# A change to a kernel

A Trainium2 kernel in Tile. Each change is traced through the code before it is run; then its result is given, and at the end why.

## The inputs

From the reference program:

~~~python
D_MODEL = 1024
BATCH = 1
SEQ = 1024
DEPTH = 1
HG_HEADS = 4
HG_DK = 128
HG_DV = 128
HG_CHUNK = 64
HG_QK_WIDTH = HG_HEADS * HG_DK
HG_V_WIDTH = HG_HEADS * HG_DV
ATT_Q_HEADS = 8
ATT_KV_HEADS = 2
ATT_GROUP = ATT_Q_HEADS // ATT_KV_HEADS
ATT_HEAD_DIM = 64
ATT_Q_WIDTH = ATT_Q_HEADS * ATT_HEAD_DIM
ATT_KV_WIDTH = ATT_KV_HEADS * ATT_HEAD_DIM
WINDOW = 128
ATT_BLOCK = 128
PROJ_SIZES = (HG_QK_WIDTH, HG_QK_WIDTH, HG_V_WIDTH, HG_V_WIDTH,
              ATT_Q_WIDTH, ATT_KV_WIDTH, ATT_KV_WIDTH, D_MODEL, D_MODEL)
PROJ_WIDTH = sum(PROJ_SIZES)
N_GROUPS = 4
EXPERTS_PER_GROUP = 8
N_EXPERTS = N_GROUPS * EXPERTS_PER_GROUP
TOP_K_IN_GROUP = 2
D_EXPERT = 512
MOE_BLOCK = 256
DN_ALPHA = (2.0 * DEPTH) ** 0.25
DN_BETA = (8.0 * DEPTH) ** -0.25
LN_EPS = 1e-5
RMS_EPS = 1e-6
NEG_INF = -1e30
kernel_name = "hybrid_hgrn2_swa_hiermoe_deepnorm"
_drawn_inputs = setup_inputs
def setup_inputs(seed: int = 0) -> dict:
    key = jax.random.key(seed)
    ks = jax.random.split(key, 20)
    n = jax.random.normal
    f32 = jnp.float32
    L = DEPTH
    return {
        "x": n(ks[0], (BATCH, SEQ, D_MODEL), f32),
        "lb_logits": 0.1 * n(ks[1], (DEPTH + 1, HG_QK_WIDTH), f32),
        "w_in": n(ks[2], (L, D_MODEL, PROJ_WIDTH), f32) * D_MODEL ** -0.5,
        "hg_norm_w": 1.0 + 0.02 * n(ks[3], (L, HG_DV), f32),
        "sinks": 0.5 * n(ks[4], (L, ATT_Q_HEADS), f32),
        "w_branch_a": n(ks[5], (L, HG_V_WIDTH, D_MODEL), f32) * HG_V_WIDTH ** -0.5,
        "w_branch_b": n(ks[6], (L, ATT_Q_WIDTH, D_MODEL), f32) * ATT_Q_WIDTH ** -0.5,
        "w_out": n(ks[7], (L, D_MODEL, D_MODEL), f32) * (D_MODEL ** -0.5 * DN_BETA),
        "ln1_g": 1.0 + 0.02 * n(ks[8], (L, D_MODEL), f32),
        "ln1_b": 0.02 * n(ks[9], (L, D_MODEL), f32),
        "router_group_w": n(ks[10], (L, D_MODEL, N_GROUPS), f32) * D_MODEL ** -0.5,
        "router_group_b": 0.01 * n(ks[11], (L, N_GROUPS), f32),
        "router_expert_w": n(ks[12], (L, D_MODEL, N_EXPERTS), f32) * D_MODEL ** -0.5,
        "router_expert_b": 0.01 * n(ks[13], (L, N_EXPERTS), f32),
        "w_exp_gate": n(ks[14], (L, N_EXPERTS, D_MODEL, D_EXPERT), f32) * D_MODEL ** -0.5,
        "w_exp_up": n(ks[15], (L, N_EXPERTS, D_MODEL, D_EXPERT), f32) * D_MODEL ** -0.5,
        "w_exp_down": n(ks[16], (L, N_EXPERTS, D_EXPERT, D_MODEL), f32) * (D_EXPERT ** -0.5 * DN_BETA),
        "ln2_g": 1.0 + 0.02 * n(ks[17], (L, D_MODEL), f32),
        "ln2_b": 0.02 * n(ks[18], (L, D_MODEL), f32),
    }
def setup_inputs(seed=0):
    import zlib
    import numpy as np
    out = dict(_drawn_inputs(seed))
    spreads = {}
    factors = {'lb_logits': 7.395,
     'hg_norm_w': 22.478,
     'sinks': 19.7,
     'router_group_b': 25.445,
     'router_expert_b': 5.706,
     'ln2_g': 8.265,
     'ln2_b': 8.349}
    for name, (base, spread) in spreads.items():
        noise = np.random.default_rng([zlib.crc32(name.encode()), seed]).standard_normal(out[name].shape)
        drawn = base * np.exp(spread * noise) if base else spread * noise
        out[name] = __import__('jax').numpy.asarray(drawn.astype(out[name].dtype))
    for name, factor in factors.items():
        out[name] = (out[name] * factor).astype(out[name].dtype)
    return out
~~~

## The kernel

This version passes the check below. Parts that the changes do not touch are left out, as marked.

~~~python
import numpy as np
import concourse.bass as bass
import concourse.tile as tile
from concourse import mybir
F32 = mybir.dt.float32
F32R = mybir.dt.float32r
I32 = mybir.dt.int32
AF = mybir.ActivationFunctionType
ALU = mybir.AluOpType
AX = mybir.AxisListType
PSUM = bass.MemoryType.PSUM
DRAM = bass.MemoryType.DRAM
T = 1024
D = 1024
NE = 32
ALPHA = 2.0 ** 0.25
LN_EPS = 1e-5
RMS_EPS = 1e-6
NEG = -1e30
FAR = 2048.0
LAST = (7, 15, 23, 31)
ORDER = tuple(e for e in range(NE) if e not in LAST) + LAST
LEVELS = (64, 32, 16, 8, 4, 2, 1)
def constants():
    r = np.arange(128)[:, None]
    c = np.arange(128)[None, :]
    parts = {}
    parts["ident"] = (r == c)
    parts["le"] = (r <= c)
    parts["lt"] = (r < c)
    parts["gt"] = (r > c)
    parts["ones"] = np.ones((128, 128))
    parts["slot"] = np.tile(np.arange(128)[None, :], (128, 1))
    parts["low"] = np.tile(np.arange(32)[None, :] - 64, (128, 1))
    parts["group"] = np.tile(np.arange(32)[None, :] // 8 - 64, (128, 1))
    parts["tok"] = np.arange(8)[None, :] * 128 + r - FAR
    for h in LEVELS[2:]:
        parts[f"lev{h}"] = (r // (2 * h) == c // (2 * h)) & (r % (2 * h) < h) & (c % (2 * h) >= h)
    slope = 2.0 ** -(np.arange(8) + 1.0)
    dist = np.mod(r - c, 128)
    parts["alibi"] = np.concatenate([-slope[2 * i + par] * dist for par in range(2) for i in range(4)], axis=1)
    where, at, arrays = {}, 0, []
    for k, a in parts.items():
        a = np.asarray(a, np.float32)
        where[k] = (at, at + a.shape[1])
        at += a.shape[1]
        arrays.append(a)
    return np.ascontiguousarray(np.concatenate(arrays, axis=1)), where
CONST, WHERE = constants()
NCORE = WHERE["tok"][1]
class Builder:
    S2 = {"ob", "as", "aph", "apl", "ach", "acl", "oT", "hq", "hk", "hl", "hv", "hg", "hkd", "hkT", "hqb", "hst", "hE", "hS", "hsq", "ho",
          "rxT", "rlT", "hh", "hth", "htl"}
    NQ = 18
    NX = 9
    NRAW = 14
    LA = 3
    def __init__(self, tc, aps):
        self.tc, self.nc, self.a = tc, tc.nc, aps
        self.pairs = {}
    def tile(self, shape, dt, tag, bufs, name=None):
        name = name or tag
        if tag in self.S2:
            tag, bufs = "s2", self.n2
        pool = self.base if tag in ("q8", "st2", "base") else self.sb
        if tag == "base":
            tag = name
        return pool.tile(list(shape), dt, name=name, tag=tag, bufs=bufs)
    def q8(self, shape, dt=F32, name="q8"):
        return self.tile(shape, dt, "q8", self.NQ, name)
    def q4(self, shape, pair, dt=F32):
        if pair in self.pairs:
            t = self.pairs.pop(pair)[:, 1024:2048]
        else:
            t = self.pairs[pair] = self.q8([128, 2048], dt, str(pair[0]))
            t = t[:, 0:1024]
        return self.shaped(t, shape)
    @staticmethod
    def shaped(t, shape):
        if len(shape) == 2:
            return t
        names = "abc"[:len(shape) - 1]
        return t.rearrange("p (%s) -> p %s" % (" ".join(names), " ".join(names)), **{n: k for n, k in zip(names, shape[1:])})
    def st2(self, shape=(128, 512)):
        return self.tile(shape, F32, "st2", 4)
    def bank(self, tag, shape=(128, 512)):
        return self.ps.tile(list(shape), F32, name=tag, tag=tag, bufs=self.banks[tag])
    def split(self, hi, lo, src, eng=None):
        self.nc.scalar.copy(hi, src)
        (eng or self.nc.vector).tensor_sub(lo, src, hi.bitcast(F32))
    def halved(self, src, eng=None):
        hi, lo = self.parts(src.shape)
        self.split(hi, lo, src, eng)
        return hi, lo
    def parts(self, shape):
        t = self.q8([128, 2048], F32R, "hl")
        return self.shaped(t[:, 0:1024], shape), self.shaped(t[:, 1024:2048], shape)
    def mm3(self, out, lh, ll, rh, rl, start, stop):
        mm = self.nc.tensor.matmul
        mm(out, lh, rh, start=start, stop=False)
        mm(out, lh, rl, start=False, stop=False)
        mm(out, ll, rh, start=False, stop=stop)
    def c(self, name):
        lo, hi = WHERE[name]
        return self.const[:, lo:hi]
    def warm(self, n):
        if n:
            ps = self.bank("mm")
            for _ in range(n):
                self.nc.tensor.matmul(ps[:, 0:128], self.c("ident"), self.c("ident"), start=True, stop=True)
    WARM = {63: 11, 65: 5, 66: 14, 67: 5}
    def pe_order(self):
        return self.tc.manual_schedule(engines={mybir.EngineType.PE})
    def all_order(self):
        e = mybir.EngineType
        return self.tc.manual_schedule(engines={e.PE, e.Activation, e.DVE, e.Pool, e.SP})
    def x4(self, shape=(128, D), dt=F32, name="x4"):
        return self.tile(shape, dt, "x4", self.NX, name)
    def setup(self):
        nc, a = self.nc, self.a
        nc.scalar.preload_act_table_set("natural_log_exp_and_others")
        self.const = self.tile([128, NCORE], F32, "base", 1, "const")
        self.mhalf = self.tile([128, 8], F32, "base", 1, "mhalf")
        nc.vector.memset(self.mhalf, -0.5)
        dr = self.dr
        self.x1d = dr.tile([T, D], F32, name="x1d")
        self.zd = dr.tile([T, D], F32, name="zd")
        self.oad = dr.tile([4, 128, T], F32, name="oad")
        self.obd = dr.tile([4, 128, T], F32, name="obd")
        self.gated = dr.tile([16, 128, T], F32, name="gated")
        self.hq = dr.tile([128, 4, T], F32, name="hqd")
        self.hk = dr.tile([128, 4, T], F32, name="hkd")
        self.hl = dr.tile([128, 4, T], F32, name="hld")
        self.hv = dr.tile([T, 512], F32, name="hvd")
        self.hg = dr.tile([T, 512], F32, name="hgd")
        self.tab = dr.tile([128, 64], F32, name="tab")
    def setup_more(self):
        nc, a = self.nc, self.a
        nc.sync.dma_start(self.const, a["const"][:, 0:NCORE])
        lo, hi = WHERE["alibi"]
        self.alibi = self.tile([128, hi - lo], F32, "alibi", 1)
        nc.sync.dma_start(self.alibi, a["const"][:, lo:hi])
        self.sink = self.tile([128, 8], F32, "sink", 1)
        nc.sync.dma_start(self.sink, a["sinks"].partition_broadcast(128))
        self.negc = self.tile([128, 1], F32, "negc", 1)
        nc.vector.memset(self.negc, NEG)
    def load_x(self, half, j):
        raw = self.q4([128, 2, 512], ("xr", half, j // 2))
        self.nc.sync.dma_start(raw, self.a["xt"][half, j])
        return raw
    def split_x(self, half, raws):
        self.xh.append([])
        self.xl.append([])
        for raw in raws:
            h, l = self.halved(raw)
            self.xh[half].append(h)
            self.xl[half].append(l)
            yield
    def xT(self, k, t0, n):
        half, o = t0 // 512, t0 % 512
        return self.xh[half][k // 2][:, k % 2, o:o + n], self.xl[half][k // 2][:, k % 2, o:o + n]
    def wload(self, c0):
        return [self.wload_half(c0, q) for q in range(2)]
    def wload_half(self, c0, q):
        raw = self.q4([128, 4, 256], ("wr", c0))
        self.nc.sync.dma_start(raw, self.a["w_in"][c0 // 256, q])
        return raw
    def wsplit(self, raws):
        return [self.wsplit_half(raw) for raw in raws]
    def wsplit_half(self, raw):
        return self.halved(raw)
    def proj_T(self, w, ct, half):
        ps = self.bank("mm")
        s = slice(ct * 128, ct * 128 + 128)
        for k in range(8):
            h, l = w[k // 4]
            xh, xl = self.xT(k, half * 512, 512)
            self.mm3(ps, h[:, k % 4, s], l[:, k % 4, s], xh, xl, k == 0, k == 7)
            yield 0.64
        return ps
    def proj_t(self, w, pair):
        ps = self.bank("mm", (128, 2, 256))
        for i in range(2):
            for k in range(8):
                h, l = w[k // 4]
                xh, xl = self.xT(k, (2 * pair + i) * 128, 128)
                self.mm3(ps[:, i], xh, xl, h[:, k % 4], l[:, k % 4], k == 0, k == 7)
                yield 0.32
        return ps
    @staticmethod
    def run(gen):
        while True:
            try:
                next(gen)
            except StopIteration as e:
                return e.value
    @staticmethod
    def weave(main, filler, total, start=0.0):
        fed, t = 0.0, 0.0
        for i, fn in enumerate(main):
            while t is not None and fed < start + i * (total - start) / len(main):
                t = next(filler, None)
                fed += t or 0.0
            fn()
        while t is not None:
            t = next(filler, None)
    def att_proj(self):
# ... lines 208 to 218 left out
        self.aq = [self.q4([128, 4, 256], ("aq", i // 2)) for i in range(4)]
        def keep(ps, ch, ct, half):
            for b in range(2):
                nc.scalar.activation(self.aq[2 * half + b][:, 2 * ch + ct], ps[:, 256 * b:256 * b + 256], AF.Copy, scale=0.125)
        def query(w, ch, half):
            for ct in range(2):
                keep(self.run(self.proj_T(w, ct, half)), ch, ct, half)
        def first():
            w, xs = [], self.split_x(0, x0)
            gens = [self.proj_T(w, ct, 0) for ct in range(2)]
# ... lines 229 to 239 left out
        for _ in self.split_x(1, x1):
# ... lines 241 to 247 left out
        self.av = self.tile([128, 8, 2, 2, 64], F32R, "av", 1)
        self.ksh = self.tile([128, 2, 2, 128], F32R, "ksh", 1)
        self.ksl = self.tile([128, 2, 2, 128], F32R, "ksl", 1)
# ... lines 251 to 265 left out
    def attention(self):
        nc = self.nc
        lo, hi = slice(0, 64), slice(64, 128)
        V = {}
        def prep(n):
            o = (n % 2) * 128
            q = self.aq[n // 2]
            qs = self.tile([128, 2, 4, 128], F32R, "aqs", 2)
# ... lines 274 to 285 left out
        def scores(n, g):
# ... lines 287 to 293 left out
            s = self.tile([128, 4, 128], F32, "as", 2)
# ... lines 295 to 305 left out
            m = self.tile([128, 4], F32, "am", 2)
            nc.vector.tensor_reduce(m, s, axis=AX.X, op=ALU.max)
            nc.vector.tensor_tensor(m, m, self.sink[:, g::2], op=ALU.max)
            sk = self.tile([128, 4], F32, "ask", 2)
            nc.vector.tensor_sub(sk, self.sink[:, g::2], m)
            nm = self.tile([128, 4], F32, "anm", 2)
            nc.vector.tensor_scalar(nm, m, -1.0, None, op0=ALU.mult)
            nc.scalar.activation(sk, sk, AF.Exp)
            den = self.tile([128, 4], F32, "ad", 2)
# ... lines 315 to 320 left out
        def turn(n, g):
# ... lines 322 to 325 left out
            parts = [self.tile([128, 4, 128], F32R, nm, 2) for nm in ("aph", "apl")]
            self.split(*parts, pt)
            V["p", n, g] = [(n, parts)]
            if n:
                le, gt = (self.c(nm)[:, None, :].to_broadcast([128, 4, 128]) for nm in ("le", "gt"))
                own = [self.tile([128, 4, 128], F32R, nm, 2) for nm in ("ach", "acl")]
# ... lines 332 to 335 left out
        def values(n, g):
# ... lines 337 to 342 left out
            if g == 0:
                V["o", n] = self.tile([128, 4, 128], F32, "oT", 3)
            o = V["o", n][hi if g else lo]
            low = self.tile([128, 4, 128], F32, "ob", 2)[lo]
# ... lines 347 to 358 left out
    def out_T(self, src, dst, n, tag):
        nc = self.nc
        ps = self.bank(tag, (128, 4, 128))
        for k in range(4):
            nc.tensor.transpose(ps[:, k], src[:, k * 128:k * 128 + 128], self.c("ident"))
        t = self.tile([128, 4, 128], F32, "oT", 3)
        nc.scalar.copy(t, ps)
        self.store_T(t, dst, n)
    def store_T(self, t, dst, n):
        self.nc.sync.dma_start(dst.rearrange("k p t -> p k t")[:, :, n * 128:n * 128 + 128], t)
    def hg_consts(self):
        nc, a = self.nc, self.a
        l = self.tile([128, 2, 4], F32, "lbl", 1)
        nc.sync.dma_start(l, a["lb"].rearrange("n (h p) -> p n h", p=128))
        m = self.tile([128, 4], F32, "lbm", 1)
# ... lines 374 to 378 left out
        self.lb = self.tile([128, 4], F32, "lb", 1)
        self.om = self.tile([128, 4], F32, "om", 1)
        nc.vector.tensor_mul(self.lb, l[:, 0], m)
        nc.vector.tensor_scalar(self.om, self.lb, -1.0, 1.0, op0=ALU.mult, op1=ALU.add)
        self.nw = self.tile([128, 128], F32, "base", 1, "nw")
# ... lines 384 to 400 left out
    def token_rows(self, d, pair, c0):
        return d.rearrange("(n p) c -> p n c", p=128)[:, 2 * pair:2 * pair + 2, c0:c0 + 256]
    def forget(self, c0, w):
        nc = self.nc
        for half in range(2):
            for ct in range(2):
                hd = (c0 - 512) // 128 + ct
                ts = slice(half * 512, half * 512 + 512)
                ps = yield from self.proj_T(w, ct, half)
                e = self.st2()
                nc.scalar.activation(e, ps, AF.Exp, scale=-1.0)
                nc.scalar.activation(e, e, AF.Ln, bias=1.0)
                nc.scalar.activation(e, e, AF.Exp, scale=-1.0)
                nc.vector.tensor_scalar(e, e, self.om[:, hd:hd + 1], self.lb[:, hd:hd + 1], op0=ALU.mult, op1=ALU.add)
                lf = self.st2()
                nc.scalar.activation(lf, e, AF.Ln)
                nc.vector.tensor_scalar(e, e, -1.0, 1.0, op0=ALU.mult, op1=ALU.add)
                nc.sync.dma_start(self.hk[:, hd, ts], e)
                nc.sync.dma_start(self.hl[:, hd, ts], lf)
    def query(self, c0, w):
        for half in range(2):
            for ct in range(2):
                ps = yield from self.proj_T(w, ct, half)
                e = self.silu(ps, (128, 512))
                self.nc.sync.dma_start(self.hq[:, c0 // 128 + ct, half * 512:half * 512 + 512], e)
    def value(self, c0, w):
        for pair in range(4):
            ps = yield from self.proj_t(w, pair)
            e = self.st2((128, 2, 256))
            self.nc.scalar.copy(e, ps)
            self.nc.sync.dma_start(self.token_rows(self.hv, pair, c0 - 1024), e)
    def gate(self, c0, w):
        for pair in range(4):
            ps = yield from self.proj_t(w, pair)
            e = self.silu(ps, (128, 2, 256))
            ev = e.rearrange("p i (h v) -> p (i h) v", v=128)
            self.nc.vector.tensor_mul(ev, ev, self.nw[:, None, :].to_broadcast([128, 4, 128]))
            self.nc.sync.dma_start(self.token_rows(self.hg, pair, c0 - 1536), e)
    def branch_gate(self, c0, w):
        nc = self.nc
        for ct in range(2):
            for half in range(2):
                ps = yield from self.proj_T(w, ct, half)
                e = self.st2()
                nc.scalar.activation(e, ps, AF.Tanh, scale=0.5)
                nc.vector.tensor_scalar(e, e, 0.5, 0.5, op0=ALU.mult, op1=ALU.add)
                nc.sync.dma_start(self.gated[(c0 - 2816) // 128 + ct, :, half * 512:half * 512 + 512], e)
    def silu(self, ps, shape):
        nc = self.nc
        e = self.st2(shape)
        nc.scalar.activation(e, ps, AF.Tanh, scale=0.5)
        nc.vector.tensor_scalar(e, e, 0.5, 0.5, op0=ALU.mult, op1=ALU.add)
        nc.vector.tensor_mul(e, e, ps)
        return e
    def hgrn(self):
        nc = self.nc
        mm = nc.tensor.matmul
        V = {}
        lo, hi = WHERE[f"lev{LEVELS[2]}"][0], WHERE["lev1"][1]
        lev = self.tile([128, hi - lo], F32, "lev", 1)
        nc.sync.dma_start(lev, self.a["const"][:, lo:hi])
        def mask(name):
            m = self.c("ident") if name == 0 else lev[:, WHERE[f"lev{name}"][0] - lo:WHERE[f"lev{name}"][1] - lo]
            return m.bitcast(I32)[:, None, :].to_broadcast([128, 4, 128])
        def load(n):
            t0 = slice(n * 128, n * 128 + 128)
            for nm, src in (("hl", self.hl[:, :, t0]), ("hk", self.hk[:, :, t0]), ("hq", self.hq[:, :, t0]),
                            ("hv", self.hv[t0].rearrange("p (h k) -> p h k", h=4)),
                            ("hg", self.hg[t0].rearrange("p (h k) -> p h k", h=4))):
                V[nm, n] = self.tile([128, 4, 128], F32, nm, 2)
                nc.sync.dma_start(V[nm, n], src)
        def prep_diag(n):
            V["st", n] = self.tile([128, 4, 128], F32, "hst", 1)
            nc.gpsimd.memset(V["st", n], 0.0)
        def diag(n):
            pp = self.bank("pb", (128, 4, 128))
            for hd in range(4):
                mm(pp[:, hd], V["hk", n][:, hd], V["hq", n][:, hd], start=True, stop=True)
            nc.vector.copy_predicated(V["st", n], mask(0), pp)
        def prep_level(n, h):
            q, kT, b = V["hq", n], V["hk", n], V["hl", n]
            ns = 4 * (64 // h)
            def view(t):
                return t.rearrange("p h (s two x) -> p (h s) two x", two=2, x=h)
            e = self.tile([128, 4, 128], F32, "hE", 2)
            ev, bv, qv, kv = view(e), view(b), view(q), view(kT)
            ref = bv[:, :, 0, h - 1:h].to_broadcast([128, ns, h])
            nc.scalar.activation(ev[:, :, 1], bv[:, :, 1], AF.Exp)
            if h > 1:
                nc.vector.tensor_sub(ev[:, :, 0], ref, bv[:, :, 0])
                nc.scalar.activation(ev[:, :, 0], ev[:, :, 0], AF.Exp)
                nc.vector.tensor_mul(ev[:, :, 0], ev[:, :, 0], kv[:, :, 0])
            else:
                nc.gpsimd.tensor_copy(ev[:, :, 0], kv[:, :, 0])
            nc.vector.tensor_mul(ev[:, :, 1], ev[:, :, 1], qv[:, :, 1])
            nc.vector.tensor_add(bv[:, :, 1], bv[:, :, 1], ref)
            V["e", n, h] = e
        def level(n, h):
            e, st = V.pop(("e", n, h)), V["st", n]
            pp = self.bank("pb", (128, 4, 128))
            for hd in range(4):
                if h == 64:
                    mm(pp[0:64, hd, 64:128], e[:, hd, 0:64], e[:, hd, 64:128], start=True, stop=True)
                elif h == 32:
                    mm(pp[0:32, hd, 32:64], e[:, hd, 0:32], e[:, hd, 32:64], start=True, stop=True)
                    mm(pp[64:96, hd, 96:128], e[:, hd, 64:96], e[:, hd, 96:128], start=True, stop=True)
                else:
                    mm(pp[:, hd], e[:, hd], e[:, hd], start=True, stop=True)
            if h == 64:
                nc.scalar.copy(st[0:64, :, 64:128], pp[0:64, :, 64:128])
            elif h == 32:
                nc.scalar.copy(st[0:32, :, 32:64], pp[0:32, :, 32:64])
                nc.scalar.copy(st[64:96, :, 96:128], pp[64:96, :, 96:128])
            else:
                nc.vector.copy_predicated(st, mask(h), pp)
        def prep_decay(n):
            b = V["hl", n]
            kdT = self.tile([128, 4, 128], F32, "hkT", 1)
            for hd in range(4):
                nc.scalar.activation(kdT[:, hd], b[:, hd], AF.Exp, scale=-1.0, bias=b[:, hd, 127:128])
            nc.vector.tensor_mul(kdT, kdT, V["hk", n])
            qb = self.tile([128, 4, 128], F32, "hqb", 1)
            nc.scalar.activation(qb, b, AF.Exp)
            ebl = self.tile([128, 4], F32, "hebl", 2)
            nc.gpsimd.tensor_copy(ebl, qb[:, :, 127])
            nc.vector.tensor_mul(qb, qb, V["hq", n])
            V["d", n] = kdT, qb, ebl
        def decay(n):
            kdT, _, _ = V["d", n]
            kp = self.bank("pb", (128, 4, 128))
            for hd in range(4):
                nc.tensor.transpose(kp[:, hd], kdT[:, hd], self.c("ident"))
            kd = self.tile([128, 4, 128], F32, "hkd", 1)
            nc.scalar.copy(kd, kp)
            V["kd", n] = kd
        def state(n):
            kd, v, ebl = V.pop(("kd", n)), V["hv", n], V["d", n][2]
            sp = self.bank("pb", (128, 4, 128))
            for hd in range(4):
                mm(sp[:, hd], kd[:, hd], v[:, hd], start=True, stop=True)
            S = self.tile([128, 4, 128], F32, "hS", 2)
            if n == 0:
                nc.scalar.copy(S, sp)
            else:
                for hd in range(4):
                    nc.vector.scalar_tensor_tensor(S[:, hd], V["S", n - 1][:, hd], ebl[:, hd:hd + 1], sp[:, hd],
                                                   op0=ALU.mult, op1=ALU.add)
            V["S", n] = S
        def output(n):
            st, v, qb, gt = V.pop(("st", n)), V["hv", n], V["d", n][1], V["hg", n]
            op = self.bank("pb", (128, 4, 128))
            for hd in range(4):
                mm(op[:, hd], st[:, hd], v[:, hd], start=True, stop=n == 0)
                if n:
                    mm(op[:, hd], qb[:, hd], V["S", n - 1][:, hd], start=False, stop=True)
            sq = self.tile([128, 4, 128], F32, "hsq", 1)
            nc.scalar.activation(sq, op, AF.Square)
            ss = self.tile([128, 4], F32, "hss", 2)
            nc.vector.tensor_reduce(ss, sq, axis=AX.X, op=ALU.add)
            self.rsqrt(ss, 1.0 / 128, RMS_EPS)
            o = self.tile([128, 4, 128], F32, "ho", 2)
            for hd in range(4):
                nc.vector.scalar_tensor_tensor(o[:, hd], op[:, hd], ss[:, hd:hd + 1], gt[:, hd], op0=ALU.mult, op1=ALU.mult)
            V["o", n] = o
        def out(n):
            self.out_T(V.pop(("o", n)).rearrange("p h d -> p (h d)"), self.oad, n, "pb")
        none = lambda: None
        groups = []
        for n in range(8):
            at = 11 * n
            groups.append((at, lambda n=n: prep_diag(n), lambda n=n: diag(n)))
            for i, h in enumerate(reversed(LEVELS)):
                pre = lambda n=n, h=h: prep_level(n, h)
                if i == 3 and n < 7:
                    pre = lambda n=n, h=h: (load(n + 1), prep_level(n, h))
                groups.append((at + 1 + i, pre, lambda n=n, h=h: level(n, h)))
            groups.append((at + 8, lambda n=n: prep_decay(n), lambda n=n: decay(n)))
# ... lines 578 to 580 left out
        groups.sort(key=lambda t: t[0])
        load(0)
        ahead = 2
        for _, pre, _ in groups[:ahead]:
            pre()
        def group(i):
            if i + ahead < len(groups):
                groups[i + ahead][1]()
            groups[i][2]()
        return [lambda i=i: group(i) for i in range(len(groups))]
    def rsqrt(self, ap, scale, eps):
        nc = self.nc
        nc.vector.tensor_scalar(ap, ap, scale, eps, op0=ALU.mult, op1=ALU.add)
        nc.gpsimd.tensor_tensor(ap, ap, self.mhalf[:, 0:ap.shape[1]], op=ALU.pow)
    def mixing_loads(self):
# ... lines 596 to 599 left out
        def load_wab(jt, when):
            raw = self.q4([128, 2, 4, 128], ("wab", jt // 2))
            for i in range(2):
                self.nc.sync.dma_start(raw[:, i], wv[i][:, :, jt * 128:jt * 128 + 128])
            self.at(2 * when, lambda: self.halves(self.wab, jt, raw), True)
        def load_o(b, half, nm, j):
            raw = self.q4([128, 2, 512], ("o", nm))
            d = self.obd if nm == "b" else self.oad
            self.nc.sync.dma_start(raw, d.rearrange("k p t -> p k t")[:, 2 * j:2 * j + 2, half * 512:half * 512 + 512])
            self.at(2 * b + 2, lambda: self.halves(self.ot, (nm, j), raw))
        def load_gates(half, jt):
            self.gates[jt] = []
            for b in range(2):
                g = self.st2()
                nc.sync.dma_start(g, self.gated[8 * b + jt, :, half * 512:half * 512 + 512])
                self.gates[jt].append(g)
        return load_wab, load_o, load_gates
    def at(self, b, fn, first=False):
        d = self.stages.setdefault(b, [])
        d.insert(0 if first else len(d), fn)
    def halves(self, dst, key, raw, eng=None):
        dst[key] = self.halved(raw, eng)
    def mixing_start(self):
        load_wab, load_o, load_gates = self.loads = self.mixing_loads()
        def first():
            for j in range(4):
                load_o(-2, 0, "ba"[j // 2], j % 2)
        def second():
            for fn in self.stages.pop(-2):
                fn()
            for jt in range(2):
                load_wab(jt, -1)
            load_gates(0, 0)
        def third():
            for fn in self.stages.pop(-2):
                fn()
            load_wab(2, 1)
        return first, second, third
    def mixing(self):
        nc = self.nc
        g1, b1 = self.x4(name="ln1_g"), self.x4(name="ln1_b")
        self.wr = self.tile([128, 8, 36], F32, "wr", 1)
        self.br = self.tile([36, 1], F32, "br", 1)
        def constants():
            for t, name in ((g1, "ln1_g"), (b1, "ln1_b")):
                nc.sync.dma_start(t, self.a[name].partition_broadcast(128))
            nc.sync.dma_start(self.wr, self.a["w_r"].rearrange("(k p) c -> p k c", p=128))
            nc.sync.dma_start(self.br, self.a["b_r"][:, None])
# ... lines 648 to 650 left out
        self.rank = self.tile([128, 8, 2], F32, "rank", 1)
        self.eid = self.tile([128, 8, 2], F32, "eid", 1)
        self.wt = self.tile([128, 8, 2], F32, "wt", 1)
        wov = self.a["w_out"].rearrange("(k p) c -> p k c", p=128)
        wo, xr, mg, u, before = {}, {}, {}, {}, {}
        wab, ot, gates, stages, halves = self.wab, self.ot, self.gates, self.stages, self.halves
        load_wab, load_o, load_gates = self.loads
        def at(d, b, fn):
            d.setdefault(b, []).append(fn)
        def load_wo(b, p):
            raw = self.q4([128, 2, 512], ("wo", p // 2))
            c, kp = p // 4, p % 4
            self.nc.sync.dma_start(raw, wov[:, 2 * kp:2 * kp + 2, c * 512:c * 512 + 512])
            self.at(2 * b + 2, lambda: halves(wo, p, raw, nc.gpsimd))
        def load_xr(i):
            xr[i] = self.x4(name="xr")
            nc.sync.dma_start(xr[i], self.a["x"][i * 128:i * 128 + 128, :])
# ... lines 668 to 680 left out
            def post():
                ga, gb = gates.pop(jt)
                nc.vector.tensor_mul(ga, ga, pss[0])
                nc.vector.tensor_mul(gb, gb, pss[1])
                nc.vector.tensor_add(ga, ga, gb)
                mh, ml = mg[jt // 2]
                self.split(mh[:, jt % 2], ml[:, jt % 2], ga)
            return post
        def project(b, i, c):
# ... lines 690 to 697 left out
            if c == 0:
                u[i] = self.x4(name="u"), self.tile([128, 2, 6], F32, "lst", 2)
            def post():
                t, st = u[i]
                cs = slice(c * 512, c * 512 + 512)
                nc.vector.scalar_tensor_tensor(t[:, cs], xr[i][:, cs], ALPHA, ps, op0=ALU.mult, op1=ALU.add)
                nc.vector.bn_stats(st[:, c], t[:, cs])
                if c == 1:
                    mv = self.stats(st, LN_EPS)
                    self.at(2 * b + 2, lambda: norm(2 * b + 2, i, t, mv), True)
            return post
        def norm(b, i, t, mv):
# ... lines 710 to 715 left out
            for n, d in enumerate(batch[1]):
# ... lines 717 to 719 left out
                elif i == batch[0][-1]:
                    self.late_stages.setdefault(b + d, []).append(fn)
        def store(i, t):
            for d in (self.x1d, self.zd):
                nc.sync.dma_start(d[i * 128:i * 128 + 128, :], t)
# ... lines 725 to 771 left out
    def stats(self, st, eps):
        mv = self.tile([128, 2], F32, "lmv", 2)
        self.nc.vector.bn_aggr(mv, st)
        self.rsqrt(mv[:, 1:2], 1.0, eps)
        return mv
    def scale(self, t, mv, g, b, c):
        stt = self.nc.vector.scalar_tensor_tensor
        cs = slice(c * 512, c * 512 + 512)
        stt(t[:, cs], t[:, cs], mv[:, 0:1], g[:, cs], op0=ALU.subtract, op1=ALU.mult)
        stt(t[:, cs], t[:, cs], mv[:, 1:2], b[:, cs], op0=ALU.mult, op1=ALU.add)
    def bcast(self, name, tag):
        t = self.x4(name=name)
        self.nc.sync.dma_start(t, self.a[name].partition_broadcast(128))
        return t
    def small(self, n, nm, bufs=1):
        return self.tile([128] + (list(n) if isinstance(n, tuple) else [n]), F32, "r" + nm, bufs)
    BATCHES = ((0, 1), (4, 5, 6, 10, 14)), ((2, 3), (4, 5, 6, 10, 14)), ((4, 5), (2, 3, 4, 6, 7)), ((6, 7), (1, 2, 2, 3, 4))
    def router(self, batch):
        nc, vec, t = self.nc, self.nc.vector, self.small
        V = {}
        low = self.c("low")
        n = len(batch)
        lT = self.tile([36, n, 128], F32, "rlT", 1)
        def turn(i, x1):
            V["xT", i] = []
            for j in range(2):
                ps = self.bank("pb", (128, 4, 128))
                for k in range(4):
                    nc.tensor.transpose(ps[:, k], x1[:, (4 * j + k) * 128:(4 * j + k + 1) * 128], self.c("ident"))
                xT = self.tile([128, 4, 128], F32, "rxT", 2)
                nc.scalar.copy(xT, ps)
                V["xT", i].append(xT)
        def logits(i, _):
            lg = self.pa[0:36, 0:128]
            for j, xT in enumerate(V.pop(("xT", i))):
                for k in range(4):
                    nc.tensor.matmul(lg, self.wr[:, 4 * j + k], xT[:, k], start=j + k == 0, stop=j == 1 and k == 3)
            nc.scalar.activation(lT[:, i - batch[0]], lg, AF.Identity, bias=self.br)
        def first_max(vals, w, nm, ix):
            mx = t((n, 1), nm + "m")
            vec.tensor_reduce(mx, vals, axis=AX.X, op=ALU.max)
            c = t((n, w), nm + "c")
            for k in range(n):
                vec.scalar_tensor_tensor(c[:, k], vals[:, k], mx[:, k], low[:, 0:w], op0=ALU.is_ge, op1=ALU.mult)
            vec.tensor_reduce(ix, c, axis=AX.X, op=ALU.min)
            return mx
# ... lines 818 to 881 left out
                    vec.tensor_scalar(at[:, k, j], self.c("slot"), self.rank[:, b0 + k, j:j + 1], None, op0=ALU.is_equal)
            V["t"] = at, pay
        def enter():
            at, pay = V["t"]
            for k in range(n):
                for j in range(2):
                    nc.tensor.matmul(self.table, at[:, k, j], pay[:, k, j].rearrange("p c e -> p (c e)"),
                                     start=batch[k] + j == 0, stop=batch[k] == 7 and j == 1)
        return turn, logits, choose, place, enter
    def slots(self):
# ... lines 892 to 895 left out
        self.gi = self.tile([128, 32], I32, "base", 1, "gi")
        self.tw = self.tile([128, 32], F32, "base", 1, "tw")
# ... lines 898 to 901 left out
        self.V = {}
# ... lines 903 to 906 left out
        mx = self.tile([128, 1], F32, "cmx", 1)
        nc.vector.tensor_reduce(mx, cn, axis=AX.X, op=ALU.max)
        self.most = self.tile([128, 1], I32, "base", 1, "cmi")
        nc.vector.tensor_copy(self.most, mx)
        self.warm(20)
    def column(self, t, e):
        x = ORDER[e]
        return t[:, x:x + 1]
    def gather(self, e):
        if e < NE:
            self.gather_rows(self.xg[e % 2], self.x1d, e)
    def gather_rows(self, to, rows, e):
        self.nc.gpsimd.indirect_dma_start(to, None, rows, bass.IndirectOffsetOnAxis(ap=self.column(self.gi, e), axis=0),
                                          bounds_check=T - 1, oob_is_err=False)
    def accumulate(self, idx, y):
        self.nc.gpsimd.indirect_dma_start(self.zd, bass.IndirectOffsetOnAxis(ap=idx, axis=0), y, None,
                                          bounds_check=T - 1, oob_is_err=False, compute_op=ALU.add)
    def first_pieces(self):
        self.pieces = []
        def gu(e):
            self.pieces.extend((e, m, kp) for m in ("w_g", "w_u") for kp in range(4))
        def d(e):
            self.pieces.extend((e, "w_d", k) for k in range(4))
        gu(0)
        for e in range(NE - 1):
            gu(e + 1)
            d(e)
        d(NE - 1)
        self.raws, self.fetched = {}, []
    def whole(self, e, m):
        return e == NE - 1 or e == NE - 2 and m != "w_d"
    def fetch(self, first=False):
        n = len(self.fetched)
        if 2 * n >= len(self.pieces) or first and n >= self.NRAW:
            return
        e, m, k = self.pieces[2 * n]
        r = self.q8([128, 2, D] if m == "w_d" else [128, 4, 512], name="er")
        ins = self.nc.sync.dma_start(r, self.a[m][ORDER[e], k // 2])
        if n >= self.DEEP:
            self.after(ins, self.fetched[n - self.DEEP])
        self.fetched.append(ins)
        self.raws[n] = r
    DEEP = 4
    def after(self, ins, other, why="order"):
        D_ = mybir.DependencyInfo(mybir.DependencyClass.Sync, mybir.DependencyReason.DATA)
        self.tc.add_manual_dep(getattr(ins, "ins", ins), getattr(other, "ins", other).name, D_, reason=why)
    def turn_x(self, e):
        nc = self.nc
        if e >= NE:
            return
        x = self.xg[e % 2]
        pss = []
        for j in range(2):
            ps = self.bank("pb", (128, 4, 128))
            for k in range(4):
                nc.tensor.transpose(ps[:, k], x[:, (4 * j + k) * 128:(4 * j + k + 1) * 128], self.c("ident"))
            pss.append(ps)
        def post():
            whole = self.whole(e, "w_g")
            xh = self.x4([128, 8, 128], F32 if whole else F32R, "xh")
            xl = None if whole else self.x4([128, 8, 128], F32R, "xl")
            for j, ps in enumerate(pss):
                if whole:
                    nc.scalar.copy(xh[:, 4 * j:4 * j + 4], ps)
                else:
                    self.split(xh[:, 4 * j:4 * j + 4], xl[:, 4 * j:4 * j + 4], ps)
            self.V["x", e] = xh, xl
            self.gather(e + 2)
        return post
    def turn_h(self, e):
        nc = self.nc
        hh = self.V.pop(("h", e))
        ps = self.bank("pb", (128, 4, 128))
        for k in range(4):
            nc.tensor.transpose(ps[:, k], hh[:, k * 128:k * 128 + 128], self.c("ident"))
        def post():
            if self.whole(e, "w_d"):
                th, tl = self.tile([128, 4, 128], F32, "hth", 2), None
                nc.scalar.copy(th, ps)
            else:
                th = self.tile([128, 4, 128], F32R, "hth", 2)
                tl = self.tile([128, 4, 128], F32R, "htl", 2)
                self.split(th, tl, ps)
            self.V["hT", e] = th, tl
        return post
    def product(self, out, xh, xl, h, l, start, stop):
        if l is None:
            self.nc.tensor.matmul(out, xh, h, start=start, stop=stop)
        else:
            self.mm3(out, xh, xl, h, l, start, stop)
    def piece(self, e, m, k):
        nc = self.nc
        part = lambda t, *i: None if t is None else t[(slice(None),) + i]
        if m == "w_d":
            th, tl = self.V["hT", e]
            if k == 0:
                self.V["d", e] = self.bank("mm"), self.bank("mm")
            if e == NE - 1:
                if k < 3:
                    return None
                todo = [(c, j) for c in range(2) for j in range(4)]
            else:
                todo = [(c, k) for c in range(2)]
            for c, j in todo:
                h, l = self.V["w", e, m, j]
                cs = slice(512 * c, 512 * c + 512)
                self.product(self.V["d", e][c], th[:, j], part(tl, j), h[:, 0, cs], part(l, 0, cs), j == 0, j == 3)
            return (lambda: self.result(e)) if k == 3 else None
        h, l = self.V.pop(("w", e, m, k))
        if k == 0:
            self.V[m, e] = self.bank("mm")
        ps = self.V[m, e]
        xh, xl = self.V["x", e]
        for i in range(2):
            self.product(ps, xh[:, 2 * k + i], part(xl, 2 * k + i), h[:, i], part(l, i), k + i == 0, k == 3 and i == 1)
        if k < 3:
            return None
        def post():
            if m == "w_g":
                hh = self.tile([128, 512], F32, "hh", 2)
                nc.scalar.activation(hh, ps, AF.Silu)
                self.V["h", e] = hh
            else:
                hh = self.V["h", e]
                nc.vector.tensor_mul(hh, hh, ps)
        return post
    def result(self, e):
        nc = self.nc
        pss = self.V.pop(("d", e))
        tw = self.column(self.tw, e)
        if e >= NE - len(LAST):
            self.finish(e, pss, tw)
            return
        y = self.x4(name="y")
        for j, ps in enumerate(pss):
            nc.scalar.activation(y[:, j * 512:j * 512 + 512], ps, AF.Copy, scale=tw)
        self.accumulate(self.column(self.gi, e), y)
    def halve(self, i):
        if i >= len(self.pieces):
            return
        raw = self.raws[i // 2]
        n = raw.shape[1] // 2
        raw = raw[:, n * (i % 2):n * (i % 2) + n]
        self.V[("w",) + self.pieces[i]] = (raw, None) if self.whole(*self.pieces[i][:2]) else self.halved(raw)
    def step(self, at, fn):
        self.steps.setdefault(int(at), []).append(fn)
    def moe(self):
        n = len(self.pieces)
        post = self.turn_x(0)
        self.warm(6)
        post()
        self.steps = {}
        def turn(i, fn):
            post = fn()
            self.step(i + 1, post)
        at = {p: i for i, p in enumerate(self.pieces)}
        turns = {3: [lambda: self.turn_x(1)]}
        for e in range(NE):
            g = at[e, "w_u", 3] + 4
            turns.setdefault(g, []).append(lambda e=e: self.turn_h(e))
            if e + 2 < NE:
                turns.setdefault(at[e, "w_d", 1], []).append(lambda e=e: self.turn_x(e + 2))
        self.final(at[NE - len(LAST) - 1, "w_d", 3])
        for i in range(n):
            self.halve(i + self.LA)
            self.now = i
            for fn in self.steps.pop(i, []):
                fn()
            for fn in turns.pop(i, []):
                turn(i, fn)
            post = self.piece(*self.pieces[i])
            if post:
                self.step(i + 1 + (i < n - 4), post)
            if i % 2:
                self.fetch()
        while self.steps:
            self.now = min(self.steps)
            for fn in self.steps.pop(self.now):
                fn()
    def final(self, first):
        nc = self.nc
        self.zs, self.zf, self.stores = [], {}, []
        def constants():
            self.g2 = self.bcast("ln2_g", "x4")
            self.b2 = self.bcast("ln2_b", "x4")
        def load(i):
            z = self.q4([128, D], ("z", i // 2))
            nc.sync.dma_start(z, self.zd[i * 128:i * 128 + 128, :])
            self.zs.append(z)
        def rows(e):
            self.zf[e] = self.q4([128, D], ("zf", e // 2))
            self.gather_rows(self.zf[e], self.zd, e)
        def sums(i):
            s = self.tile([128, 1], F32, "fs", 3)
            nc.scalar.activation(self.x4(name="w"), self.zs[i], AF.Copy, accum_out=s)
            return s
        def store(i):
            self.stores.append(nc.sync.dma_start(self.a["out"][i * 128:i * 128 + 128, :], self.zs[i]))
        self.step(first - 1, constants)
        for i in range(8):
            self.step(first + 6 + i, lambda i=i: load(i))
            self.step(first + 14 + 3 * i, lambda i=i: self.norm2(self.zs[i], sums(i), lambda: store(i)))
        for j in range(len(LAST)):
            self.step(first + 6 + j, lambda j=j: rows(NE - len(LAST) + j))
        self.stored = first + 14 + 3 * 7 + 3
    def norm2(self, z, s, then):
        nc, vec = self.nc, self.nc.vector
        m, v = self.tile([128, 1], F32, "fm", 3), self.tile([128, 1], F32, "fv", 3)
        if s.shape[1] == 2:
            vec.tensor_scalar(m, s[:, 0:1], s[:, 1:2], -1.0 / D, op0=ALU.add, op1=ALU.mult)
        else:
            vec.tensor_scalar(m, s, -1.0 / D, None, op0=ALU.mult)
        def square():
            nc.scalar.activation(self.x4(name="w"), z, AF.Square, bias=m, accum_out=v)
        def gain():
            self.rsqrt(v, 1.0 / D, LN_EPS / ALPHA ** 2)
            vec.scalar_tensor_tensor(z, z, m, self.g2, op0=ALU.add, op1=ALU.mult)
        def shift():
            vec.scalar_tensor_tensor(z, z, v, self.b2, op0=ALU.mult, op1=ALU.add)
            then()
        square()
        self.step(self.now + 1, gain)
        self.step(self.now + 2, shift)
    def finish(self, e, pss, tw):
        nc = self.nc
        z, s = self.zf[e], self.tile([128, 2], F32, "fs2", 3)
        for j, ps in enumerate(pss):
            c = slice(j * 512, j * 512 + 512)
            nc.vector.scalar_tensor_tensor(z[:, c], ps, tw, z[:, c], op0=ALU.mult, op1=ALU.add, accum_out=s[:, j:j + 1])
        def write():
            ins = nc.gpsimd.indirect_dma_start(self.a["out"], bass.IndirectOffsetOnAxis(ap=self.column(self.gi, e), axis=0), z, None,
                                               bounds_check=T - 1, oob_is_err=False)
            for other in self.stores:
                self.after(ins, other)
        self.norm2(z, s, lambda: self.step(max(self.stored, self.now), write) if self.now < self.stored else write())
    def overflow(self):
        tc, nc = self.tc, self.nc
        rv = nc.values_load(self.most[0:1, 0:1], min_val=0, max_val=T, skip_runtime_bounds_check_because="counts of T tokens")
        with tc.If(rv > 128):
            with tc.For_i(128, rv, 128):
                self.next_places()
                with tc.For_i(0, NE, 1) as e:
                    self.more(e)
    def next_places(self):
# ... lines 1151 to 1153 left out
        for i in range(8):
            for j in range(2):
# ... lines 1156 to 1161 left out
                vec.tensor_scalar(at, self.c("slot"), self.rank[:, i, j:j + 1], None, op0=ALU.is_equal)
                nc.tensor.matmul(tab, at, pay.rearrange("p c e -> p (c e)"), start=i + j == 0, stop=i == 7 and j == 1)
        out = self.small(64, "otab", 1)
        vec.tensor_scalar(out[:, 0:32], tab[:, 0:32], FAR, None, op0=ALU.add)
        vec.tensor_copy(out[:, 32:64], tab[:, 32:64])
        nc.sync.dma_start(self.tab, out)
    def more(self, e):
        nc = self.nc
        tb = self.tile([128, 2, 1], F32, "otb", 1)
        nc.sync.dma_start(tb, self.tab.rearrange("p (c e) -> p c e", c=2)[:, :, bass.ds(e, 1)])
        ix = self.tile([128, 1], I32, "oix", 1)
# ... lines 1173 to 1184 left out
        for nm in ("w_g", "w_u"):
            ps = self.bank("mm")
            for k in range(8):
                w = self.st2()
# ... lines 1189 to 1191 left out
        hh = self.tile([128, 512], F32, "hh", 2)
# ... lines 1193 to 1197 left out
        hT = self.tile([128, 4, 128], F32, "rxT", 2)
        nc.scalar.copy(hT, ps)
        y = self.x4()
        for j in range(2):
            ps = self.bank("mm")
            for k in range(4):
                w = self.st2()
                wv = self.a["w_d"][bass.ds(e, 1), k // 2].rearrange("o p i c -> (o p) i c")
                nc.sync.dma_start(w, wv[:, k % 2, j * 512:j * 512 + 512])
                nc.tensor.matmul(ps, hT[:, k], w, start=k == 0, stop=k == 3)
            nc.scalar.activation(y[:, j * 512:j * 512 + 512], ps, AF.Copy, scale=tb[:, 1])
        self.accumulate(ix, y)
    def build(self):
        pool = self.tc.tile_pool
        with pool(name="base", bufs=1) as self.base, pool(name="dr", bufs=1, space=DRAM) as self.dr:
# ... lines 1213 to 1230 left out
            with pool(name="sb3", bufs=1, reuse_waits="tile") as self.sb:
# ... lines 1232 to 1238 left out
                with pool(name="ps4", bufs=1, space=PSUM, reuse_waits="tile") as self.ps, self.all_order():
                    self.moe()
def blocks(w):
    n = 2048 // w.shape[2]
    return np.ascontiguousarray(w.reshape(NE, 2, n, 128, w.shape[2]).transpose(0, 1, 3, 2, 4))
# ... lines 1244 to 1266 left out
def kernel(**inputs):
    import concourse.bacc as bacc
    from concourse.bass_utils import run_bass_kernel_spmd as run
    nc = bacc.Bacc("TRN2", target_bir_lowering=False, num_devices=1)
    arr = arrays(inputs)
    aps = {k: nc.dram_tensor(k, v.shape, F32, kind="ExternalInput").ap() for k, v in arr.items()}
    out = nc.dram_tensor("out", (1, T, D), F32, kind="ExternalOutput").ap()
    aps["out"] = out.rearrange("b t d -> (b t) d")
    with tile.TileContext(nc) as tc:
        Builder(tc, aps).build()
    return run(nc, [arr], core_ids=[0]).results[0]["out"]
~~~

## The check

Each version is built for the chip and then run in the instruction-level simulator with its race detector on. The run must end, and the outputs must be finite and agree with the reference within bounds. A version can fail by a data race, a semaphore race, a deadlock, NaN or inf, wrong values, a read of memory that it has not written, or a refusal by the build. The simulator fills memory that was never written with NaN and refuses most reads of bytes that still belong to an earlier tile. Tile gives a tile its slot at its first write; tiles of one tag take their slots in the order in which the code first writes them, while other ready work may be reordered; a deadlock over slots is found when the kernel is built.

## Change 1, to the kernel above

~~~diff
--- before.py
+++ after.py
@@ -20,6 +20,7 @@
 FAR = 2048.0
 LAST = (7, 15, 23, 31)
 ORDER = tuple(e for e in range(NE) if e not in LAST) + LAST
+RUNS = [slice(b, b + 32) for b in range(0, 128, 32)]
 LEVELS = (64, 32, 16, 8, 4, 2, 1)
 def constants():
     r = np.arange(128)[:, None]
@@ -461,7 +462,11 @@
         nc.sync.dma_start(lev, self.a["const"][:, lo:hi])
         def mask(name):
             m = self.c("ident") if name == 0 else lev[:, WHERE[f"lev{name}"][0] - lo:WHERE[f"lev{name}"][1] - lo]
-            return m.bitcast(I32)[:, None, :].to_broadcast([128, 4, 128])
+            return m.bitcast(I32)
+        def keep(st, name, pp):
+            for b in RUNS:
+                m = mask(name)[b, b][:, None, :].to_broadcast([32, 4, 32])
+                nc.vector.copy_predicated(st[b, :, b], m, pp[b, :, b])
         def load(n):
             t0 = slice(n * 128, n * 128 + 128)
             for nm, src in (("hl", self.hl[:, :, t0]), ("hk", self.hk[:, :, t0]), ("hq", self.hq[:, :, t0]),
@@ -469,14 +474,17 @@
                             ("hg", self.hg[t0].rearrange("p (h k) -> p h k", h=4))):
                 V[nm, n] = self.tile([128, 4, 128], F32, nm, 2)
                 nc.sync.dma_start(V[nm, n], src)
+        def blocks(out, l, r):
+            for b in RUNS:
+                mm(out[b, b], l[:, b], r[:, b], start=True, stop=True)
         def prep_diag(n):
             V["st", n] = self.tile([128, 4, 128], F32, "hst", 1)
             nc.gpsimd.memset(V["st", n], 0.0)
         def diag(n):
             pp = self.bank("pb", (128, 4, 128))
             for hd in range(4):
-                mm(pp[:, hd], V["hk", n][:, hd], V["hq", n][:, hd], start=True, stop=True)
-            nc.vector.copy_predicated(V["st", n], mask(0), pp)
+                blocks(pp[:, hd], V["hk", n][:, hd], V["hq", n][:, hd])
+            keep(V["st", n], 0, pp)
         def prep_level(n, h):
             q, kT, b = V["hq", n], V["hk", n], V["hl", n]
             ns = 4 * (64 // h)
@@ -505,14 +513,14 @@
                     mm(pp[0:32, hd, 32:64], e[:, hd, 0:32], e[:, hd, 32:64], start=True, stop=True)
                     mm(pp[64:96, hd, 96:128], e[:, hd, 64:96], e[:, hd, 96:128], start=True, stop=True)
                 else:
-                    mm(pp[:, hd], e[:, hd], e[:, hd], start=True, stop=True)
+                    blocks(pp[:, hd], e[:, hd], e[:, hd])
             if h == 64:
                 nc.scalar.copy(st[0:64, :, 64:128], pp[0:64, :, 64:128])
             elif h == 32:
                 nc.scalar.copy(st[0:32, :, 32:64], pp[0:32, :, 32:64])
                 nc.scalar.copy(st[64:96, :, 96:128], pp[64:96, :, 96:128])
             else:
-                nc.vector.copy_predicated(st, mask(h), pp)
+                keep(st, h, pp)
         def prep_decay(n):
             b = V["hl", n]
             kdT = self.tile([128, 4, 128], F32, "hkT", 1)
@@ -1066,7 +1074,8 @@
             turns.setdefault(g, []).append(lambda e=e: self.turn_h(e))
             if e + 2 < NE:
                 turns.setdefault(at[e, "w_d", 1], []).append(lambda e=e: self.turn_x(e + 2))
-        self.final(at[NE - len(LAST) - 1, "w_d", 3])
+        first = at[NE - len(LAST) - 1, "w_d", 3]
+        self.final(first)
         for i in range(n):
             self.halve(i + self.LA)
             self.now = i
@@ -1077,8 +1086,9 @@
             post = self.piece(*self.pieces[i])
             if post:
                 self.step(i + 1 + (i < n - 4), post)
-            if i % 2:
-                self.fetch()
+            if i % 2 and (i > first + 1 or 2 * len(self.fetched) < first + 20):
+                for _ in range(1 if i < first + 4 else 2):
+                    self.fetch()
         while self.steps:
             self.now = min(self.steps)
             for fn in self.steps.pop(self.now):
@@ -1104,14 +1114,14 @@
             self.stores.append(nc.sync.dma_start(self.a["out"][i * 128:i * 128 + 128, :], self.zs[i]))
         self.step(first - 1, constants)
         for i in range(8):
-            self.step(first + 6 + i, lambda i=i: load(i))
-            self.step(first + 14 + 3 * i, lambda i=i: self.norm2(self.zs[i], sums(i), lambda: store(i)))
+            self.step(first + 3 + 2 * (i // 2), lambda i=i: load(i))
+            self.step(first + 18 + 2.4 * i, lambda i=i: self.step(self.now + 1, lambda s=sums(i): self.norm2(self.zs[i], s, lambda: store(i))))
         for j in range(len(LAST)):
-            self.step(first + 6 + j, lambda j=j: rows(NE - len(LAST) + j))
-        self.stored = first + 14 + 3 * 7 + 3
+            self.step(first + 4 + j, lambda j=j: rows(NE - len(LAST) + j))
+        self.stored = int(first + 18 + 2.4 * 7) + 6
     def norm2(self, z, s, then):
         nc, vec = self.nc, self.nc.vector
-        m, v = self.tile([128, 1], F32, "fm", 3), self.tile([128, 1], F32, "fv", 3)
+        m, v = self.tile([128, 1], F32, "fm", 4), self.tile([128, 1], F32, "fv", 4)
         if s.shape[1] == 2:
             vec.tensor_scalar(m, s[:, 0:1], s[:, 1:2], -1.0 / D, op0=ALU.add, op1=ALU.mult)
         else:
@@ -1124,9 +1134,8 @@
         def shift():
             vec.scalar_tensor_tensor(z, z, v, self.b2, op0=ALU.mult, op1=ALU.add)
             then()
-        square()
-        self.step(self.now + 1, gain)
-        self.step(self.now + 2, shift)
+        for n, fn in ((1, square), (2, gain), (4, shift)):
+            self.step(self.now + n, fn)
     def finish(self, e, pss, tw):
         nc = self.nc
         z, s = self.zf[e], self.tile([128, 2], F32, "fs2", 3)
~~~

### Trace

1. The diff, hunk by hunk.
- `RUNS`: four slices 0:32, 32:64, 64:96, 96:128.
- `mask`, `keep`: the mask loses its broadcast. `keep` issues four `copy_predicated` of [32,4,32], from a "pb" bank into the "hst" tile.
- `blocks`, `diag`, `level`: for h ≤ 16 and the diagonal, one 128x128 matmul becomes four 32x32-output matmuls, start and stop both True.
- `moe`: `first` gets a name, and fetching ("q8" tiles, SP queue) pauses and later doubles.
- `final`: `load`, `rows`, `sums`, `norm2` and `stored` move ("q8", "x4", "fs").
- `norm2`: "fm" and "fv" go from 3 to 4 slots, and square, gain and shift go to now+1, +2, +4.

2. Do the small blocks cover every element the masks select? A `lev{h}` mask requires `r // (2 * h) == c // (2 * h)`. For h=16 the cells are 32 wide and aligned, and for h=8, 4, 2, 1 they nest inside; the identity is diagonal. All selected cells lie in [b, b] blocks. `prep_diag` memsets the whole tile, so skipped cells keep 0 as before, until h=64 and h=32 fill theirs through unchanged copies. The values are the same.

3. Is any unwritten PSUM read? `blocks(pp[:, hd], ...)` writes `out[b, b]` for all four hd and all four b. `keep` reads `pp[b, :, b]`: the same partitions and columns, all heads. The off-diagonal blocks are never read at these levels. Each matmul is its own group. The Trainium skill's PSUM page says `first_mm` clears bits, not data, over bank x written quadrants, so head 1's block at quadrant 0 leaves head 0's result there intact. Nothing accumulates.

4. Are the operands legal? lhsT and rhs are [128, 32] float32 from partition 0; the output starts at 0, 32, 64 or 96. The skill's TensorE page lists 0/32/64/96 as output starts, and the passing h=32 case already writes `pp[64:96, ...]` with M=32. Only start 96 is new. All four use the full 128 rows, so no two different row tiles meet in one bank. On the Vector side, mask, st and pp all start in quadrant b, only pp is in PSUM, and mask is int32 like before. `[b, b][:, None, :]` is [32,1,32], broadcast to [32,4,32]. Legal on the printed rules.

5. Piece numbers. gu(0) is 0..7, then per e gu(e+1) at 8+12e and d(e) at 16+12e. So d(27) is 340..343 and `first` = 343; gu(29) 344..351, d(28) 352..355, gu(30) 356..363, d(29) 364..367, gu(31) 368..375, d(30) 376..379, d(31) 380..383; n=384, 192 fetches. gu(30), gu(31) and d(31) are `whole`, with no "hl" tile.

6. Fetch counts, taking the first fill as `NRAW` = 14 (its call is left out). The length before odd i is 14+(i-1)/2. `2 * len < 363` holds up to i=335 (len 181), giving 182. From 337 to 343 nothing is fetched. 345 gives 183; 347, 185; 349, 187; 351, 189; 353, 191; 355, 192. `halve(i + 3)` needs raw (i+3)//2: at 345 that is 174, at 360 it is 181. Every raw is fetched in code before it is halved.

7. Does "q8" (18 slots) lock up? Extra tiles: z pairs at 346, 348, 350, 352; zf pairs at 347, 349. At the end of 345: 9 raws + 3 hl = 12. End of 347: 10 raws + 3 hl + 2 = 15. End of 349: 11 + 3 + 4 = 18, exactly full, after piece 349 on PE releases its hl. At 350, hl353 waits for piece 350, whose hl is ready, so PE runs on; raw 176 then goes and z pair 2 fits. At 351, hl354 waits for piece 351 in the same way, and 18 are held.

8. The tight point is fetches 187 and 188 at i=351 with no free slot. In tag order come f187, f188, hl355, z pair 3, f189, f190, f191. Piece 352 frees hl352 for f187. It needs hT(28), whose turn was at 343 with its post at 344. Piece 353 frees hl353 for f188; the preceding turn_x(30) reads rows gathered long before. Piece 354 frees hl354 for hl355. That halving frees raw 177 for z pair 3. Piece 355 frees hl355 for f189. Raws 178 and 179 go after pieces 357 and 359, for f190 and f191; those pieces need xh(30), copied at 354 by ACT, which is not blocked by then. No cycle appears, provided "mm" has room for d(28)'s two banks beside w_u(29), whose evacuation is at 353; the bank counts are in left-out lines.

9. The next squeeze is at 361: raws 180..191 (12) + 6 = 18. hl364 waits for piece 361; hl365 at 362 waits for raw 181, freed by piece 363. Both are PE work on whole weights with xh(30) present and their bank already open. hl365 frees raw 182, hl366 fits at 363, and hl367 waits for piece 364, whose hT(29) came at 356. w_g(30)'s Silu at 361 stands before hl365 on ACT. After that the count falls. This closes on PE progress.

10. Is zd complete when read? result(27) is stepped to 343+2 = 345, where `accumulate` is issued. The first load is at 346 and the first `rows` at 347, later in code, so Tile orders them after the write. Experts 28..31 do not accumulate in `result`.

11. Steps: sums at t = 361, 363, 365, 368, 370, 373, 375, 377. norm2 is at t+1, square t+2, gain t+3, shift and store t+5. The last store is at 382; `stored` = 377+6 = 383, so every store is in the list before `write` runs. Experts 28 and 29 finish at 357 and 369 and queue their write at 383; 30 and 31 shift at 385 and 388 and write directly. Every step goes to a later key, and the tail loop takes the minimum. `s=sums(i)` is evaluated when the outer lambda runs, with i bound.

12. Small tags: "fv" lives from square to shift. At 372 i=3, i=4 and expert 29 overlap: 3 of 4. "fs" lives one step. "x4": g2, b2, xh, xl, y and junk w keep their number; the junk tiles die at once. That tag closes without a new holder.

13. Forecast: no fault follows from the printed lines. The riskiest new access is fetch 187/188 into a full "q8", closed by pieces 352 and 353 releasing their halves on PE without waiting for ACT. The remaining doubts are the output start at partition 96 and the unseen bank counts. A pass is expected.

Verdict before the run: it passes the check (chance of passing: 77 in 100).

### Result

The version passed the check. It also gave the right result on a Trainium2 chip.

## Why change 1 passed

A near version deadlocked:

~~~text
DeadlockException: Deadlock detected!
Tile hl_12998 (needed by I-12999, InstTensorCopy from kernel.py::90) is waiting for a slot of tag 'q8' of pool 'base' (bufs=18); all of that tag's slots are held by er_12646, er_12679, er_12713, er_12744, er_12764, er_12904, er_12934, er_12936, er_12969, er_12971, er_12994, er_12996, z_12889, z_12922, z_12955, z_12985, zf_12909, zf_12941.
If the tiles on a line above must be live at the same time, raise bufs= for their tag or give some of them another tag.
  line 1284, in kernel: with tile.TileContext(nc) as tc:
~~~

From that version to this one:

~~~diff
--- before.py
+++ after.py
@@ -1115,8 +1115,8 @@
         self.step(first - 1, constants)
         for i in range(8):
-            self.step(first + 2 + 2 * (i // 2), lambda i=i: load(i))
+            self.step(first + 3 + 2 * (i // 2), lambda i=i: load(i))
             self.step(first + 18 + 2.4 * i, lambda i=i: self.step(self.now + 1, lambda s=sums(i): self.norm2(self.zs[i], s, lambda: store(i))))
         for j in range(len(LAST)):
-            self.step(first + 3 + j, lambda j=j: rows(NE - len(LAST) + j))
+            self.step(first + 4 + j, lambda j=j: rows(NE - len(LAST) + j))
         self.stored = int(first + 18 + 2.4 * 7) + 6
     def norm2(self, z, s, then):
~~~

The tightest place is tag `"q8"`, `NQ = 18`. With first = 343, each pass runs `self.halve(i + self.LA)`, then the steps, then the fetches. `self.step(first + 3 + 2 * (i // 2), lambda i=i: load(i))` puts the last z pair at step 352, behind the halving of piece 355 in that pass. Once pieces 352 to 354 have run, that halving finds raws 177 to 188 (12), three z pairs and two zf pairs: 17 held, one slot free. Splitting piece 355 then releases raw 177, whose slot the last z pair can take.

With `first + 2` the last z pair comes at step 351, ahead of that pass's two fetches. The slots that pieces 352, 353 and 354 give back go to it and to the two raws. The message lists exactly that: twelve er, four z, two zf, no hl. The waiting tile, hl_12998, needed by an InstTensorCopy, is likely piece 355's split. Raw 177 is released only after that split; the z and zf tiles are released by work queued later.

The rule, stated under The check, is that tiles of one tag take slots in code order. The zf pairs also move by a step, but both are placed by 351 in either version, so the load line decides.

The trace in hindsight. The forecast was right. Step 8 decided it: its order "f187, f188, hl355, z pair 3" is what the near version reverses, and the twelve er of the message, raws 177 to 188, agree with the fetch count of step 6. Step 4 is false in "Only start 96 is new": the printed passing matmuls of these levels start at 0 and 64, so start 32 is new as well. Step 13 calls fetch 187/188 the riskiest access; the place of the z pair behind hl355 is what held. The run settles the open doubts about output start 96 and the bank counts, on the chip too. Step 6 assumed a first fill of 14 from left-out lines, and step 8 left the "mm" bank counts open.

To carry over. When a change moves loads and fetches that share one tag, list that tag's tiles in code order around the fullest pass, and check that a tile whose first write lets an older slot go comes before long-lived tiles take the last slots.
